# A change to a kernel

A Trainium2 kernel in raw Bass. Each change is traced through the code before it is run; then its result is given, and at the end why.

## The inputs

From the reference program:

~~~python
D_MODEL = 1024
BATCH = 1
SEQ = 512
DEPTH = 2
HEAD_DIM = 64
D_FF = 4 * D_MODEL
RMS_EPS = 1e-6
RWKV_HEADS = 8
RWKV_WIDTH = RWKV_HEADS * HEAD_DIM
RWKV_DECAY_LORA = 64
RWKV_A_LORA = 64
RWKV_GATE_LORA = 128
RWKV_GN_EPS = 6.4e-4
RWKV_SIZES = (RWKV_WIDTH, RWKV_WIDTH, RWKV_WIDTH, RWKV_DECAY_LORA, RWKV_A_LORA, RWKV_GATE_LORA)
RWKV_COLS = sum(RWKV_SIZES)
GDN_HEADS = 8
GDN_WIDTH = GDN_HEADS * HEAD_DIM
GDN_CONV = 4
GDN_CHUNK = 64
GDN_SIZES = (3 * GDN_WIDTH, GDN_HEADS, GDN_HEADS, GDN_WIDTH)
GDN_COLS = sum(GDN_SIZES)
EVEN_COLS = RWKV_COLS + GDN_COLS
EVEN_MIX_WIDTH = RWKV_WIDTH + GDN_WIDTH
DSA_HEADS = 8
DSA_KV_HEADS = 2
DSA_GROUP = DSA_HEADS // DSA_KV_HEADS
DSA_WIDTH = DSA_HEADS * HEAD_DIM
IDX_HEADS = 8
IDX_DIM = 64
DSA_TOPK_MAX = 256
DSA_Q_BLOCK = 128
MOBA_HEADS = 8
MOBA_WIDTH = MOBA_HEADS * HEAD_DIM
MOBA_BLOCK = 256
MOBA_TOPK = 3
MOBA_Q_BLOCK = 32
ODD_COLS = sum(ODD_SIZES)
ODD_MIX_WIDTH = DSA_WIDTH + MOBA_WIDTH
~~~

The reference program's inputs, by name, type and shape:

~~~text
x: float32 [1, 512, 1024]
norm1_g: float32 [2, 1024]
norm2_g: float32 [2, 1024]
mlp_w1: float32 [2, 1024, 4096]
mlp_w2: float32 [2, 4096, 1024]
ev_w_in: float32 [1, 1024, 3856]
ev_w_out: float32 [1, 1024, 1024]
rwkv_mu: float32 [1, 1792]
rwkv_w0: float32 [1, 512]
rwkv_w2: float32 [1, 64, 512]
rwkv_a0: float32 [1, 512]
rwkv_a2: float32 [1, 64, 512]
rwkv_g2: float32 [1, 128, 512]
rwkv_k_k: float32 [1, 512]
rwkv_k_a: float32 [1, 512]
rwkv_r_k: float32 [1, 8, 64]
rwkv_lnx_w: float32 [1, 512]
rwkv_lnx_b: float32 [1, 512]
gdn_conv_w: float32 [1, 4, 1536]
gdn_a_log: float32 [1, 8]
gdn_dt_bias: float32 [1, 8]
gdn_norm_w: float32 [1, 64]
od_w_in: float32 [1, 1024, 2888]
od_w_out: float32 [1, 1024, 1024]
dsa_q_norm: float32 [1, 64]
dsa_k_norm: float32 [1, 64]
idx_k_ln_w: float32 [1, 64]
idx_k_ln_b: float32 [1, 64]
moba_q_norm: float32 [1, 64]
moba_k_norm: float32 [1, 64]
~~~

## The kernel

This version passes the check below. Parts that the changes do not touch are left out, as marked.

~~~python
from contextlib import ExitStack, contextmanager
import numpy as np
import concourse.bass as bass
from concourse import mybir
F32 = mybir.dt.float32
F32R = mybir.dt.float32r
I32 = mybir.dt.int32
ALU = mybir.AluOpType
ACT = mybir.ActivationFunctionType
AX = mybir.AxisListType
P = 128
SEQ = 512
D = 1024
DFF = 4096
HD = 64
KT = D // P
TT = SEQ // P
W = SEQ
NH = 8
# ... lines 20 to 29 left out
RWKV_COLS = 1792
GDN_QKV = RWKV_COLS
GDN_BA = RWKV_COLS + 3 * 512
GDN_Z = GDN_BA + 2 * NH
# ... lines 34 to 64 left out
def trunk_kernel(nc, a, out):
    ctx = ExitStack()
    with ctx:
# ... lines 68 to 82 left out
        AH, AL, HL, HH = (parts(n_, 1, KT, W)[:, 0] for n_ in ("a_hi", "a_lo", "h_lo", "h_hi"))
        WH, WL = parts("w_hi", 2, KT, USLOT), parts("w_lo", 2, KT, USLOT)
        ps = ctx.enter_context(nc.psum_tensor("ps", [P, 8, 512], F32))
        bank = [ps[:, i, :] for i in range(8)]
# ... lines 87 to 99 left out
        def wide(x):
            return x.rearrange("p n w -> p (n w)")
# ... lines 102 to 144 left out
        R, K, V = (grid(o_rkv + i * 4 * W, 4, W) for i in range(3))
        GQ, GK, GV = (grid(o_gqkv + i * 4 * W, 4, W) for i in range(3))
        Z, KK, B, G, BON = (grid(o, 4, W) for o in (o_z, o_kk, o_b, o_g, o_bon))
        CUM = flat(o_cum, 4 * NC * CW).rearrange("p (c k t) -> p c k t", c=4, k=NC)
# ... lines 149 to 159 left out
        SQ_KK, SQ_GQ = ([x[:, c, :] for c in range(4)] for x in (GV, Z))
# ... lines 161 to 190 left out
        RBM, GRK, RK, MKV = ([of_tokens(x, s) for s in range(TT)] for x in (V, GV, B, K))
# ... lines 192 to 197 left out
        SCORE = grid(o_score, 3, W)
        DIST = flat(o_merge, W)
        o_bias = PARTS
        BIASW = P * TT * (TT + 1) // 2
        BIAS = grid(o_bias, 2, BIASW)
        o_att = o_bias + 2 * BIASW
        SQ1, SQK = [grid(o_att, 4, W), grid(o_att + 4 * W, 4, W)], grid(o_att + 9 * W, 2, W)
        RT = grid(o_att, 4, W)
        o_wh1, o_wl1 = PARTS + 4 * KT * W + KT * USLOT, PARTS + 4 * KT * W + 3 * KT * USLOT
        PT = [[grid(o_att, TT, W), grid(o_att + TT * W, TT, W)], [grid(o_wh1, TT, W), grid(o_wl1, TT, W)]]
        assert o_att + (2 * TT + 2) * W <= PARTS + 2 * KT * W
        ZB = [grid(o, 2, W) for o in (o_att + 2 * TT * W, o_ring + 16 * W, o_ring + 18 * W, o_score,
                                      o_score + 2 * W)]
        assert o_score + 4 * W <= PARTS
        NZ = len(ZB)
        OUTT = grid(work, TT, D)
        at = dict(norm1=0, norm2=16, mu=32, w0=46, a0=50, k_k=54, k_a=58, r_k=62, lnx_w=66,
                  lnx_b=70, conv=74)
        NPC = 122
        GDNN, DQN, DKN, LNW, LNB, MQN, MKN = range(7)
        def pc(name, i):
            return PC[:, at[name] + i:at[name] + i + 1]
        def pc2(i):
            return PC2[:, i:i + 1]
        def bias_off(i):
            return P * i * (i + 1) // 2
        bank_filled, bank_read = sem("bank_filled"), sem("bank_read")
# ... lines 225 to 232 stand in the diff
            readers += [by_] * n_
        PQ = len(readers)
        def p_reads(q):
# ... lines 236 to 243 stand in the diff
        q_k, q_ik, q_v, q_iq, q_ikm, q_ikv, q_mv = 145, 147, 148, 150, 154, 159, [155, 160]
        q_idx, q_dq, q_k2n, q_mq, q_dqn, q_mk, q_mqn, q_mkn = (
            164, 188, 192, 194, 198, 202, 206, 210)
        q_fin = 287
        VIW = P + NH
        u_out, u_mlp, u_kv, u_iq, u_mv, u_dq, u_mqk = [0, 48], [4, 52], 36, 38, 40, 42, 44
        (dma_gain, dma_par, dma_late, dma_out, ident, consts, squares, rms, h_ready, topk_rounds,
         pads_zero, lora_shifted, lora_act, conv_out, conv_used, kk_ready, sq_grp, rs_grp, bonus_in, gate_in, gate_ln,
         glog_ready, gcum_ready, l0_dve, l0_act, mix_ready, h1_ready, h_hi, h_lo, mix_hi, mix_lo, hi_ready,
         lo_ready, h1_sq, h1_hi, sq_sum, p_filled, pw_hi, pw_lo, p_hi, p_lo, token_sq, diag_ready) = (sem(n) for n in (
             "dma_gain dma_par dma_late dma_out ident consts squares rms h_ready topk_rounds "
             "pads_zero lora_shifted lora_act conv_out conv_used kk_ready sq_grp rs_grp bonus_in gate_in gate_ln "
             "glog_ready gcum_ready l0_dve l0_act mix_ready h1_ready h_hi h_lo mix_hi mix_lo hi_ready "
             "lo_ready h1_sq h1_hi sq_sum p_filled pw_hi pw_lo p_hi p_lo token_sq diag_ready").split())
        dma_x, p_read = [sem("dma_x0"), sem("dma_x1")], [sem("p_read_dve"), sem("p_read_act")]
        pr_full = [sem("pr_full0"), sem("pr_full1")]
        raw_full = [sem("raw_full0"), sem("raw_full1")]
        act_step, dve_step, pool_step = sem("act_step"), sem("dve_step"), sem("pool_step")
        (f_grow, f_kt, f_vr, f_vg, f_btok, f_ktok, f_kk, f_bd, f_kd, f_mkv, f_ks, f_u, f_y,
         f_qs, f_sr, f_sg, f_or, f_og, f_tr, f_tg) = (sem(n) for n in (
             "f_grow f_kt f_vr f_vg f_btok f_ktok f_kk f_bd f_kd f_mkv f_ks f_u f_y "
             "f_qs f_sr f_sg f_or f_og f_tr f_tg").split())
        (e_diff, e_dn, e_up, e_ra, e_kb, e_gtri, e_dsub, e_dt, r_kt, r_vr, r_vg, r_btok, r_ktok,
         r_kk, r_lt, r_rbm, r_kd, r_mkv, r_x1, r_ks, r_u, r_y, r_rs, e_state, e_og, e_oc,
         e_sqg, e_sqr, e_var, e_ln, e_rstd, e_on, r_tr, r_tg) = (sem(n) for n in (
             "e_diff e_dn e_up e_ra e_kb e_gtri e_dsub e_dt r_kt r_vr r_vg r_btok r_ktok "
             "r_kk r_lt r_rbm r_kd r_mkv r_x1 r_ks r_u r_y r_rs e_state e_og e_oc "
# ... lines 271 to 295 left out
        def _(sp):
# ... lines 297 to 316 left out
            for u, (_, _, col, w) in enumerate(tiles):
# ... lines 318 to 370 left out
        def _(pe):
# ... lines 372 to 379 left out
            def products(o, pairs, waits=None):
                n_ = len(pairs)
# ... lines 382 to 386 left out
                for i_, (k, wh, wl, xh, xl) in enumerate(pairs):
                    if waits is not None:
                        waits[1](k)
                    mm = pe.matmul(o, wh, xl, start=False, stop=(i_ == n_ - 1))
                return mm
            def bank_of(q):
                if q >= 8:
                    pe.wait_ge(p_read[readers[q - 8]], p_reads(q - 8))
                return bank[q % 8]
            def tile(u):
                w = tiles[u][3]
                o = bank_of(tile_q[u])
                pe.wait_ge(pw_lo, u + 1)
                products(o[0:w, :], [(k, PWH[:, u % 3, k, 0:w], PWL[:, u % 3, k, 0:w], PH[:, k, :], PL[:, k, :])
                                     for k in range(KT)]).then_inc(p_filled, 1)
            def first_tiles():
                o = [bank_of(tile_q[u]) for u in range(2)]
# ... lines 404 to 409 left out
                for u in range(2):
                    for k in range(KT):
                        pe.wait_ge(p_read[0], p_reads(pq["x"] + k))
                        mm = pe.matmul(o[u], PWH[:, u, k, :], PL[:, k, :], start=False, stop=(k == KT - 1))
                    mm.then_inc(p_filled, 1)
            def head_sums0(name, squared):
                for c in range(4):
                    pe.matmul(bank_of(pq[name] + c), HEADS2, squared[c], start=True, stop=True).then_inc(p_filled, 1)
            pe.wait_ge(ident, 1)
            pe.wait_ge(dma_gain, 32)
            pe.transpose(bank_of(pq["par0"])[:, 0:32], PR[0:32, :], IDENT[0:32, 0:32]).then_inc(p_filled, 1)
            for k in range(KT):
                if k % 4 == 0:
                    pe.wait_ge(dma_x[k // 4], 16)
                o = bank_of(pq["x"] + k)
# ... lines 425 to 428 left out
            o = bank_of(pq["norm"])
# ... lines 430 to 433 left out
            o = bank_of(pq["par1"])
# ... lines 435 to 439 left out
            o = bank_of(pq["abt"])
            pe.wait_ge(p_read[0], p_reads(pq["ab"]))
            for i in range(TT):
                mm = pe.transpose(o[:, 16 * i:16 * i + 16], ABF[0:16, i * P:(i + 1) * P], IDENT[0:16, 0:16])
            mm.then_inc(p_filled, 1)
            for u in range(4, 7):
                tile(u)
            pe.wait_ge(lora_act, 1)
            pe.wait_ge(dma_late, 16 * 5)
            for c in range(4):
                for i, part in enumerate(HALVES):
                    pe.matmul(bank_of(pq["wa"] + 2 * c + i), LW2[part, c * P:(c + 1) * P], WA[part, :],
                              start=True, stop=True).then_inc(p_filled, 1)
            pe.wait_ge(lora_act, 2)
            for c in range(4):
                pe.matmul(bank_of(pq["g"] + c), G2[:, c * P:(c + 1) * P], GD,
                          start=True, stop=True).then_inc(p_filled, 1)
            for u in range(7, 15):
                tile(u)
            o = bank_of(pq["cum"])
            pe.wait_ge(glog_ready, 1)
            pe.matmul(o[:, 0:32], INCL, wide(GLOG), start=True, stop=True)
            pe.matmul(o[:, 32:64], HEADS2, wide(GLOG), start=True, stop=True)
            for part in HALVES:
                for i, rows in enumerate(HALVES):
                    mm = pe.matmul(o[part, 64 + 32 * i:96 + 32 * i], HEADS2[:, rows], wide(GLOG),
                                   start=True, stop=True)
            mm.then_inc(p_filled, 1)
            for u in range(15, 19):
                tile(u)
            pe.wait_ge(sq_grp, 1)
# ... lines 471 to 481 stand in the diff
            for u in range(27, 31):
                tile(u)
            pe.wait_ge(l0_dve, 1)
            pe.wait_ge(l0_act, 1)
            pe.wait_ge(p_read[0], p_reads(pq["Z"]))
            def turn(b, src, done):
                for j in range(PAIRS):
                    mm = pe.transpose(bank[b][:, j * P:(j + 1) * P], src[:, j, :], IDENT)
                mm.then_inc(done, 1)
            def toks(s, k):
                return slice(s * P + k * HD, s * P + (k + 1) * HD)
            def head_products(s, b, lhs, span, done):
                two = span.rearrange("p (a n) -> p a n", a=2)
                for j in range(PAIRS):
                    for k, first in ((0, 0), (1, 0), (0, 1), (1, 1)):
                        p = k ^ first
                        part = HALVES[p]
                        at = j * W + s * P + k * HD
                        mm = pe.matmul(ps[HALVES[k], b + p, j * P:(j + 1) * P].rearrange("p (a t) -> p a t", a=2),
                                       lhs[part, j, toks(s, k)], two[part, :, at:at + HD], start=True, stop=True)
                mm.then_inc(done, 1)
            def both_halves(b, mats, vals, start):
                for h_ in range(NH):
                    j, q = h_ // 2, h_ % 2
                    for part in HALVES:
                        mm = pe.matmul(ps[part, b, h_ * HD:(h_ + 1) * HD], mats[part, j, q, :], vals[part, j, q, :],
                                       start=(start and h_ == 0), stop=True, skip_group_check=True)
# ... lines 509 to 524 left out
            def turned_inputs(s):
# ... lines 526 to 530 left out
                turn(3, here(GK, s), f_kt)
                turn(0, here(V, s), f_vr)
                turn(1, here(GV, s), f_vg)
            def scaled_inputs(s):
# ... lines 535 to 541 left out
                head_products(s, 0, GK, QC_KC, f_kk)
# ... lines 543 to 555 left out
            def below_blocks(s, lev):
                n = 2 * LAST * s + 2 * lev
                for g, (lt, ti) in enumerate(((LTR, TIR), (LTG, TIG))):
                    pe.wait_ge(inv_t, n + (2 if lev == 0 else g + 1))
                    both_halves(g, lt, ti, True).then_inc(inv_x, 1)
            def joined_blocks(s, lev):
                n = 2 * LAST * s + 2 * lev
                for g, (qi, xm) in enumerate(((QIR, XMR), (QIG, XMG))):
                    pe.wait_ge(inv_xm, n + g + 1)
                    if lev == 0:
                        pe.wait_ge(inv_q0, 2 * s + 2)
                    else:
                        pe.wait_ge(inv_q, 2 * (LAST - 1) * s + 2 * (lev - 1) + g + 1)
                    if lev < LAST - 1:
# ... lines 570 to 572 left out
            def state_reads(s, k):
                c = 2 * s + k
                pe.wait_ge(e_state, c + 1)
                by_state(s, k, 0, KK, SR)
                by_state(s, k, 4 * HD, GK, SG).then_inc(f_ks, 1)
            def solved(s, k):
                c = 2 * s + k
                if k == 0 and s > 0:
                    pe.wait_ge(r_tr, s)
                    pe.wait_ge(r_tg, s)
                pe.wait_ge(inv_done, 2 * s + 2)
                pe.wait_ge(r_x1, c + 1)
                one_half(k, 6, QIR[s % 2], X1R).then_inc(f_u, 1)
                pe.wait_ge(r_ks, c + 1)
                one_half(k, 7, QIG[s % 2], VG[s % 2]).then_inc(f_y, 1)
                by_state(s, k, 0, R, SR)
                by_state(s, k, 4 * HD, GQ, SG).then_inc(f_qs, 1)
            def state_sums(s, k):
                c, part = 2 * s + k, HALVES[k]
                pe.wait_ge(r_rs, c + 1)
                def outer(b, lhs, rhs, start):
                    for j in range(PAIRS):
                        for p in range(2):
                            mm = pe.matmul(ps[HALVES[p], b, j * HD:(j + 1) * HD], lhs[part, j, p, :],
                                           rhs[part, j, p, :], start=(start and j == 0), stop=True,
                                           skip_group_check=True)
                    return mm
                outer(4, KTOK[s % 2], VR[s % 2], True)
                pe.wait_ge(r_u, c + 1)
                outer(4, BTOK[s % 2], UN, False).then_inc(f_sr, 1)
# ... lines 603 to 608 stand in the diff
            def turned_out(s):
                pe.wait_ge(e_on, 2 * s + 1)
                turn(6, OR.rearrange("p j q v -> p j (q v)"), f_tr)
                pe.wait_ge(e_on, 2 * s + 2)
                turn(7, OG.rearrange("p j q v -> p j (q v)"), f_tg)
            for s in range(TT + 1):
                m, ahead, behind = s - 1, s < TT, s > 0
                if ahead:
                    turned_inputs(s)
                if behind:
                    state_reads(m, 0)
                if ahead:
                    scaled_inputs(s)
                if behind:
                    solved(m, 0)
                if ahead:
                    lower_products(s)
                if behind:
                    state_sums(m, 0)
                if ahead:
                    key_products(s)
                    key_values(s)
                if behind:
                    state_reads(m, 1)
                if behind:
                    solved(m, 1)
# ... lines 635 to 642 stand in the diff
                        below_blocks(s, lev)
                        joined_blocks(s, lev)
                    below_blocks(s, LAST - 1)
                if behind:
# ... lines 647 to 653 stand in the diff
            pe.sem_inc(bank_filled, Q0)
            def split_unit(u, q, xh, xl, dyn_u=0, dyn_q=0, waits=None):
                pe.wait_ge(lo_ready, dyn_u + (u + 1))
                for b in range(2):
                    cols = slice(b * P, (b + 1) * P)
                    products(take(q + b, dyn_q)[:, :],
                             [(k, WH[:, u % 2, k, cols], WL[:, u % 2, k, cols], xh[:, k, :], xl[:, k, :])
                              for k in range(KT)], waits if b == 0 else None).then_inc(bank_filled, 1)
            def normed_split(n):
                return (lambda k: pe.wait_ge(h_hi, KT * (n - 1) + k + 1),
                        lambda k: pe.wait_ge(h_lo, KT * (n - 1) + k + 1))
            def mlp(l):
                def quarter(i, first):
                    for v in range(first, 4):
                        split_unit(u_mlp[l] + v, q_m1[l] + 2 * v, AH, AL, i * 8, i * 16)
                    hidden = (lambda k: pe.wait_ge(h1_hi, i * 8 + (32 * l + k + 1)),
                              lambda k: pe.wait_ge(h1_ready, i * 8 + (32 * l + 4 + k + 1)))
                    for v in range(4):
                        split_unit(u_mlp[l] + 4 + v, q_m2[l] + 2 * v, HH, HL, i * 8, i * 16,
                                   hidden if v == 0 else None)
                n, u = 2 * l + 1, u_mlp[l]
                pe.wait_ge(lo_ready, u + 1)
                sums, tile0, tile1 = take(q_norm[n]), take(q_m1[l]), take(q_m1[l] + 1)
                for k in range(KT):
                    pe.wait_ge(h_hi, KT * (n - 1) + k + 1)
                    for b, o in enumerate((tile0, tile1)):
                        cols = slice(b * P, (b + 1) * P)
# ... lines 681 to 810 left out
        def _(act):
# ... lines 812 to 834 left out
            def weight_hi(u, dyn=0, q_done=None, dyn_q=0):
                act.wait_ge(raw_full[u % 2], dyn + raw_count(u))
                if q_done is not None:
                    filled(q_done, dyn_q)
                w = unit_cols(u)
                act.activation(WH[:, u % 2, :, 0:w], RAW[:, u % 2, :, 0:w], ACT.Copy).then_inc(hi_ready, 1)
            def h_split(n):
                for k in range(KT):
                    act.wait_ge(h_ready, k + 1)
                    act.activation(HH[:, k, :], SQ[n][:, k, :], ACT.Copy).then_inc(h_hi, 1)
            def tile_hi(u):
                w = tiles[u][3]
                act.wait_ge(pr_full[u % 2], 16 * (u // 2 + 1))
                if u >= 3:
                    act.wait_ge(p_filled, tile_q[u - 3] + 1)
                act.activation(PWH[:, u % 3, :, 0:w], PRAW[:, u % 2, :, 0:w], ACT.Copy).then_inc(pw_hi, 1)
            def inverse_norm(name, squared):
                q = pq[name]
                for c in range(4):
                    act.wait_ge(p_filled, q + c + 1)
                    act.activation(squared[c], bank[(q + c) % 8], ACT.Ln, bias=1e-6).then_inc(p_read[1], 1)
                act.wait_ge(p_read[1], p_reads(q + 3))
                for c in range(4):
                    last = act.activation(squared[c], squared[c], ACT.Exp, scale=-0.5)
                last.then_inc(rs_grp, 1)
            def squares0(x, squared):
                for c in range(4):
# ... lines 862 to 868 stand in the diff
            for k in range(KT):
                act.wait_ge(p_filled, pq["x"] + k + 1)
                act.activation(PH[:, k, :], bank[(pq["x"] + k) % 8], ACT.Copy, scale=pc("norm1", k)).then_inc(p_hi, 1)
                if k == 3:
                    tile_hi(1)
            for i in range(TT):
                act.activation(JUNK, XIN[:, i, :], ACT.Square, accum_out=SSQ[:, i:i + 1]).then_inc(token_sq, 1)
                act.wait_ge(token_sq, i + 1)
            tile_hi(2)
            q = pq["norm"]
            act.wait_ge(p_filled, q + 1)
            act.activation(RS[0], bank[q % 8], ACT.Ln, bias=RMS_EPS, scale=1.0 / D).then_inc(p_read[1], 1)
            act.wait_ge(p_read[1], p_reads(q))
            act.activation(RS[0], RS[0], ACT.Exp, scale=-0.5).then_inc(rms, 1)
            act.wait_ge(dma_late, 16 * 5)
            act.activation(NEA, ALOG, ACT.Exp)
            for x in range(len(tiles)):
                if x + 3 < len(tiles):
                    tile_hi(x + 3)
                if x == 1:
                    act.wait_ge(p_read[0], p_reads(pq["lora0"]))
                    act.activation(WA[0:HD, :], WA[0:HD, :], ACT.Tanh).then_inc(lora_act, 1)
                if x == 2:
                    act.wait_ge(p_read[0], p_reads(pq["lora1"]))
                    act.activation(GD, GD, ACT.Sigmoid).then_inc(lora_act, 1)
                if x == 4:
                    act.wait_ge(gate_in, 1)
                    act.activation(BETA, AB[:, :, 0:NH], ACT.Sigmoid)
                    t.link(act.activation(wide(GLOG), wide(GTMP), ACT.Abs))
                    t.link(act.activation(wide(GLOG), wide(GLOG), ACT.Exp, scale=-1.0))
                    act.activation(wide(GLOG), wide(GLOG), ACT.Ln, bias=1.0).then_inc(gate_ln, 1)
                if x == 6:
                    for c in range(4):
                        for i, (dst, bias) in enumerate(((BON, "w0"), (B, "a0"))):
                            q = pq["wa"] + 2 * c + i
                            act.wait_ge(p_filled, q + 1)
                            act.activation(dst[:, c, :], bank[q % 8], ACT.Sigmoid, bias=pc(bias, c))\
                               .then_inc(p_read[1], 1)
                if x == 7:
                    for c in range(4):
                        q = pq["g"] + c
                        act.wait_ge(p_filled, q + 1)
                        act.activation(G[:, c, :], bank[q % 8], ACT.Copy).then_inc(p_read[1], 1)
# ... lines 912 to 914 left out
                if x == 15:
                    act.wait_ge(gcum_ready, 2)
                    act.activation(wide(EG), wide(GCUM), ACT.Exp)
                    act.activation(wide(EREST), wide(EREST), ACT.Exp)
                    for p, part in enumerate(HALVES):
                        for k in range(2):
                            last = act.activation(ESTATE[part, :, k::2], bank[pq["cum"] % 8][part, 64 + 32 * k:96 + 32 * k]
                                                  .rearrange("p (c j q) -> p j c q", c=TT, q=2)[:, :, :, p], ACT.Exp)
                    last.then_inc(p_read[1], 1)
# ... lines 924 to 926 left out
                if x == 19:
                    silu0(3)
                    act.wait_ge(conv_used, 4)
                    squares0(GQ, SQ_GQ)
                    inverse_norm("kk", SQ_KK)
                if x == 23:
                    silu0(7)
                    act.wait_ge(conv_used, 8)
                    squares0(GK, SQ_GK)
                    inverse_norm("gq", SQ_GQ)
                if x == 26:
                    inverse_norm("gk", SQ_GK)
# ... lines 939 to 968 left out
            def solved(s, k):
                c, part = 2 * s + k, HALVES[k]
                act.wait_ge(f_u, c + 1)
                act.activation(flat4(UN)[part, :], ps[part, 6, :], ACT.Copy, scale=-1.0).then_inc(r_u, 1)
                act.wait_ge(f_y, c + 1)
                act.activation(flat4(VN)[part, :], ps[part, 7, :], ACT.Copy).then_inc(r_y, 1)
                act.wait_ge(f_qs, c + 1)
                act.activation(RQ[part, :, :], ps[part, 4:6, :], ACT.Copy).then_inc(r_rs, 1)
            def below_blocks(s, lev):
                for g, xm in enumerate((XMR, XMG)):
                    act.wait_ge(inv_x, 2 * LAST * s + 2 * lev + g + 1)
# ... lines 980 to 990 left out
            def turned_out(s):
                rows = slice(s * P, (s + 1) * P)
                act.wait_ge(f_tr, s + 1)
                for j in range(4):
                    last = act.activation(R[:, j, rows], bank[6][:, j * P:(j + 1) * P], ACT.Identity,
# ... lines 996 to 998 left out
                act.activation(GQ[:, :, rows], bank[7].rearrange("p (j t) -> p j t", j=4),
                               ACT.Copy, scale=pc2(GDNN)).then_inc(r_tg, 1)
            decays(0)
            for c in range(4):
                act.wait_ge(p_read[0], p_reads(pq["Z"] + c))
                act.activation(Z[:, c, :], Z[:, c, :], ACT.Silu).then_inc(conv_used, 1)
            for s in range(TT + 1):
                m, ahead, behind = s - 1, s < TT, s > 0
                if ahead:
                    token_rows(s)
                if behind:
                    solved(m, 0)
                if ahead:
                    lower_rows(s)
                    key_values(s)
                if behind:
                    solved(m, 1)
                if ahead:
# ... lines 1017 to 1020 left out
                if ahead:
                    below_blocks(s, 2)
                if behind:
                    out_squares(m)
                if ahead:
                    below_blocks(s, 3)
                if behind:
# ... lines 1028 to 1030 left out
                if ahead:
                    below_blocks(s, 4)
                if behind:
# ... lines 1034 to 1054 left out
            for k in range(KT):
                act.wait_ge(mix_ready, 2 * TT - 1 if k < 4 else 2 * TT)
                act.activation(HH[:, k, :], (R if k < 4 else GQ)[:, k % 4, :], ACT.Copy).then_inc(mix_hi, 1)
# ... lines 1058 to 1068 left out
            for v in range(2):
# ... lines 1070 to 1074 left out
                act.activation(IW[:, 2 * v:2 * v + 2, :],
                               src(q_v + v)[:, 0:2 * VIW].rearrange("p (i c) -> p i c", i=2)[:, :, P:VIW],
                               ACT.Copy, scale=float(NH) ** -0.5).then_inc(bank_read, 1)
# ... lines 1078 to 1105 left out
            for i in range(1, TT):
                for hh in range(NH):
# ... lines 1108 to 1110 left out
                    act.activation(RT[:, u % 4, 0:P * (i + 1)], src(q_idx + u)[:, 0:P * (i + 1)],
                                   ACT.Relu, scale=float(HD) ** -0.5).then_inc(bank_read, 1)
# ... lines 1113 to 1173 left out
        def _(dve):
# ... lines 1175 to 1184 left out
            def read0(ins, q):
                ins.then_inc(p_read[0], 1)
                dve.wait_ge(p_read[0], p_reads(q))
            read0(dve.tensor_copy(PC[:, 0:32], filled0(pq["par0"])[:, 0:32]), pq["par0"])
            for k in range(KT):
                o = bank[(pq["x"] + k) % 8]
                dve.wait_ge(p_hi, k + 1)
                dve.tensor_copy(XT[:, k, :], o)
                dve.scalar_tensor_tensor(out=PL[:, k, :], in0=o, scalar=pc("norm1", k), in1=as_f32(PH[:, k, :]),
                                         op0=mul, op1=sub).then_inc(p_read[0], 1)
# ... lines 1195 to 1198 left out
            def normed(name, c):
                q = pq[name] + c
# ... lines 1201 to 1212 left out
            def convolved(name, c, i):
                q, o = normed(name, c)
                dst = GQKV[:, i, :]
                t.link(dve.tensor_scalar(dst, o, pc("conv", 36 + i), None, mul))
                for back in range(1, 4):
                    ins = dve.scalar_tensor_tensor(out=dst[:, back:W], in0=o[:, 0:W - back],
                                                   scalar=pc("conv", 12 * (3 - back) + i),
                                                   in1=dst[:, back:W], op0=mul, op1=add)
                    if back < 3:
                        t.link(ins)
                ins.then_inc(p_read[0], 1)
            q = pq["par1"]
# ... lines 1225 to 1229 left out
            for i, col in enumerate((DQN, MQN)):
                dve.tensor_scalar(QW[:, i:i + 1], pc2(col), float(HD) ** -0.5, None, mul)
            for c, dst in enumerate((WA, GD)):
                _, ins = shifted(dst, "lora%d" % c, 0, 12 + c)
                ins.then_inc(p_read[0], 1)
            read0(dve.tensor_copy(VAR[:, 0:1], PC[:, 0:1]), q)
            q = pq["ab"]
            read0(dve.tensor_tensor(ABF[0:16, :], filled0(q)[0:16, :], RS[0][0:16, :], mul), q)
            shifted_tile(K, "K0", 0, 0, 4)
            q = pq["abt"]
            read0(dve.tensor_copy(wide(AB), filled0(q)[:, 0:64]), q)
# ... lines 1241 to 1250 left out
            t.link(dve.scalar_tensor_tensor(out=wide(GTMP), in0=wide(GTMP), scalar=0.0, in1=wide(GLOG),
# ... lines 1252 to 1255 left out
            for c in range(4):
                cum = CUM[:, c, :, :].rearrange("p k t -> p (k t)")
                dve.wait_ge(p_read[1], p_reads(pq["wa"] + 2 * c))
                t.link(dve.tensor_scalar(CUM[:, c, :, 1:CW],
                                         BON[:, c, :].rearrange("p (k t) -> p k t", k=NC),
                                         -float(np.exp(-0.5)), None, mul))
                t.link(dve.tensor_tensor_scan(cum, SCANM, cum, 0.0, mul, add))
            for c in range(4):
                shifted_tile(R, "R", 0, c, 0)
            dve.wait_ge(p_read[1], p_reads(pq["wa"] + 7))
            for c in range(4):
                tmp = GK[:, c, :]
                t.step(dve.tensor_scalar(tmp, B[:, c, :], pc("k_a", c), OMKA[:, c:c + 1], mul, add))
            for c in range(4):
                if c == 0:
                    t.settle()
                t.step(dve.tensor_tensor(K[:, c, :], K[:, c, :], GK[:, c, :], mul))
            t.settle()
            for c in range(4):
                dve.scalar_tensor_tensor(out=BON[:, c, :], in0=R[:, c, :], scalar=pc("r_k", c),
                                         in1=K[:, c, :], op0=mul, op1=mul).then_inc(bonus_in, 1)
            for c in range(4):
                shifted_tile(V, "V", 0, c, 8)
            o = filled0(pq["cum"])
            t.link(dve.tensor_copy(wide(GCUM), o[:, 0:32]))
            dve.tensor_tensor(wide(EREST), o[:, 32:64], wide(GCUM), sub).then_inc(gcum_ready, 1)
            t.link(dve.tensor_tensor(FSTATE.unsqueeze(3), CUM[:, :, :, CH:CW], CUM[:, :, :, CH // 2:CH // 2 + 1], sub))
            dve.tensor_tensor(FSTATE[:, :, 0:NC - 1].unsqueeze(3), FSTATE[:, :, 0:NC - 1].unsqueeze(3),
                              CUM[:, :, 1:NC, CH // 2:CH // 2 + 1], add).then_inc(gcum_ready, 1)
            for c in range(4):
                convolved("GQ", c, c)
            for c in range(4):
                convolved("GK", c, 4 + c)
                if c == 0:
                    dve.wait_ge(rs_grp, 1)
                    t.link(dve.tensor_tensor(wide(KK), wide(KK), wide(GV), mul))
# ... lines 1292 to 1306 stand in the diff
            dve.wait_ge(conv_used, 12)
            t.link(ins)
            dve.tensor_copy(VAR[:, 0:1], PC[:, 0:1]).then_inc(l0_dve, 1)
            def gated_inputs():
                for c in range(4):
                    q = pq["Z"] + c
                    read0(dve.tensor_tensor(Z[:, c, :], filled0(q), RS[0], mul), q)
                dve.wait_ge(p_read[1], sum(readers))
                dve.sem_inc(bank_read, Q0)
            def norm(n):
                dst = SQ[n]
                dve.wait_ge(rms, n + 1)
                for k in range(KT):
                    g = pc("norm1", (n // 2) * KT + k)
                    dve.scalar_tensor_tensor(out=dst[:, k, :], in0=XT[:, k, :], scalar=g, in1=RS[n],
                                             op0=mul, op1=mul).then_inc(h_ready, 1)
                for k in range(KT):
                    dve.wait_ge(h_hi, KT * (n - 1) + k + 1)
                    dve.tensor_tensor(HL[:, k, :], dst[:, k, :], as_f32(HH[:, k, :]), sub).then_inc(h_lo, 1)
            def mask(m):
                return m.unsqueeze(1).unsqueeze(1).broadcast_to([P, PAIRS, 2, HD])
            def per_head(x, s, n=HD, part=slice(0, P)):
                y = x[part, s, :].rearrange("p (j q) -> p j q", q=2)
                return y.unsqueeze(3).broadcast_to([part.stop - part.start, PAIRS, 2, n])
            def per_state(x, c):
                return x[:, :, c:c + 1].broadcast_to([P, PAIRS, HD])
            def product_of(b, w):
# ... lines 1334 to 1342 left out
            def scaled_rows(s):
                r, kk = of_tokens(R, s), of_tokens(KK, s)
                dve.wait_ge(e_up, s + 1)
                dve.tensor_tensor(r, r, EUP[:, :, :, 1:CW], mul)
                dve.tensor_tensor(kk, kk, EUP[:, :, :, 0:CH], mul).then_inc(e_ra, 1)
# ... lines 1348 to 1380 left out
            def joined_blocks(s, lev):
                n = 2 * LAST * s + 2 * lev
                inner = lev < LAST - 1
                for g, x in enumerate((TIR, TIG) if inner else (QIR[s % 2], QIG[s % 2])):
                    dve.wait_ge(inv_y, n + g + 1)
                    dve.copy_predicated(x, blocks(MERGE[:, lev + 1, :]), by_head(bank[g]))\
# ... lines 1387 to 1402 left out
            def state_sums(s, k):
# ... lines 1404 to 1408 left out
                dve.tensor_tensor(SG, SG, ps[:, 5, 0:4 * HD].rearrange("p (j v) -> p j v", j=PAIRS), add)\
                   .then_inc(e_state, 1)
# ... lines 1411 to 1437 left out
            def mixed(s):
                rows = slice(s * P, (s + 1) * P)
                r, gq = R[:, :, rows], GQ[:, :, rows]
                dve.wait_ge(r_tr, s + 1)
                t.link(dve.tensor_tensor(r, r, BON[:, :, rows], add))
                dve.tensor_tensor(r, r, G[:, :, rows], mul).then_inc(mix_ready, 1)
                dve.wait_ge(r_tg, s + 1)
                dve.tensor_tensor(gq, gq, Z[:, :, rows], mul).then_inc(mix_ready, 1)
            decay_steps(0)
            scaled_rows(0)
            gated_inputs()
            for s in range(TT + 1):
                m, ahead, behind = s - 1, s < TT, s > 0
                if ahead:
                    row_decays(s)
                if behind:
                    state_reads(m, 0)
                if ahead:
                    gated_products(s)
                if behind:
                    solved(m, 0)
                if ahead:
                    lower_products(s)
                if behind:
                    state_sums(m, 0)
                if ahead:
                    key_products(s)
                if behind:
# ... lines 1466 to 1476 stand in the diff
                if behind:
                    chunk_out(m)
                if s < TT - 1:
                    decay_steps(s + 1)
                if ahead:
                    joined_blocks(s, 2)
                if behind:
                    out_var(m)
                if ahead:
                    joined_blocks(s, 3)
                if behind:
                    out_scaled(m)
                if s < TT - 1:
                    scaled_rows(s + 1)
                if ahead:
                    joined_blocks(s, 4)
                if behind:
                    mixed(m)
            for k in range(KT):
                dve.wait_ge(mix_hi, k + 1)
                dve.tensor_tensor(HL[:, k, :], (R if k < 4 else GQ)[:, k % 4, :], as_f32(HH[:, k, :]), sub)\
                   .then_inc(mix_lo, 1)
            def add_square(n, k):
                dve.wait_ge(squares, KT * (n - 1) + k + 1)
                if k > 1:
                    dve.wait_ge(sq_sum, (KT - 1) * (n - 1) + k - 1)
                dve.tensor_tensor(SQ[n][:, 0, :], SQ[n][:, 0, :], SQ[n][:, k, :], add).then_inc(sq_sum, 1)
# ... lines 1504 to 1604 left out
            for n, (lo, wgt, rs) in enumerate(((0, QW[:, 0:1], SQ1[0]), (4, QW[:, 1:2], SQ1[1]),
                                               (12, pc2(MKN), SQ1[0]))):
                dve.wait_ge(n_rs, n + 3)
                dve.scalar_tensor_tensor(out=wide(L1[:, lo:lo + 4, :]), in0=wide(L1[:, lo:lo + 4, :]),
                                         scalar=wgt, in1=wide(rs), op0=mul, op1=mul).then_inc(n_used, 1)
# ... lines 1610 to 1649 left out
        @block.gpsimd
        def _(pool):
            t = Tally(pool, pool_step)
            mul = ALU.mult
            FULL = grid(o_kk, LEVELS, P)
            def select(x, base, pattern, cm, fill, op=ALU.is_ge):
                t.link(pool.affine_select(out=x, in_=x, pattern=pattern, compare_op=op, fill=fill,
                                          base=base, channel_multiplier=cm))
            t.step(pool.memset(IDENT, 0.0))
            t.step(pool.memset(ONES, 1.0))
            t.step(pool.memset(INCL, 1.0))
            t.step(pool.memset(HEADS2, 0.0))
            t.step(pool.memset(wide(FULL), 0.0))
            t.step(pool.memset(SCANM, 1.0))
            t.settle()
            pool.affine_select(out=IDENT, in_=IDENT, pattern=[[-1, P]], compare_op=ALU.not_equal, fill=1.0,
                               base=0, channel_multiplier=1).then_inc(ident, 1)
            pool.wait_ge(ident, 1)
            def tile_lo(u):
                w = tiles[u][3]
                pool.wait_ge(pw_hi, u + 1)
                pool.tensor_tensor(PWL[:, u % 3, :, 0:w], PRAW[:, u % 2, :, 0:w], as_f32(PWH[:, u % 3, :, 0:w]),
                                   ALU.subtract).then_inc(pw_lo, 1)
            for u in range(3):
                tile_lo(u)
            select(INCL, 0, [[1, P]], -1, 0.0)
            t.link(pool.memset(INCL[0:HD, HD:P], 0.0))
# ... lines 1677 to 1692 stand in the diff
            t.settle()
            pool.memset(wide(M8), 0.0).then_inc(consts, 1)
            pool.wait_ge(consts, 1)
            for part in HALVES:
                t.link(pool.tensor_copy(MERGE[part], FULL[part, :, part]))
                t.link(pool.tensor_copy(INCLC[part], INCL[part, part]))
                t.link(pool.tensor_copy(EYEC[part], IDENT[part, part]))
            t.link(pool.tensor_tensor(STRICTC, INCLC, EYEC, ALU.subtract))
            pool.memset(NMX, 0.0).then_inc(pads_zero, 1)
            def of_heads(x):
                return x.unsqueeze(1).unsqueeze(1).broadcast_to([P, PAIRS, 2, HD])
            def gate_rows(s):
                if s > 0:
                    pool.wait_ge(f_grow, s)
                g = GLOG[:, s, :].rearrange("p (j q) -> p j q", q=2).unsqueeze(3).broadcast_to([P, PAIRS, 2, HD])
                pool.tensor_tensor(GTRI, of_heads(INCLC), g, mul).then_inc(e_gtri, 1)
            def scaled_rows(s):
                k, b = of_tokens(K, s), of_tokens(B, s)
# ... lines 1711 to 1717 stand in the diff
            scaled_rows(0)
            for s in range(TT):
                if s == 1:
                    pool.memset(SR, 0.0)
                    pool.memset(SG, 0.0).then_inc(e_state, 1)
                for g, qi in enumerate((QIG, QIR)):
                    pool.wait_ge(inv_m, 2 * s + g + 1)
                    pool.tensor_tensor(qi[s % 2], qi[s % 2], of_heads(EYEC), ALU.add).then_inc(inv_q0, 1)
                if s < TT - 1:
                    gate_rows(s + 1)
                    scaled_rows(s + 1)
            def weight_lo(u, dyn=0):
                pool.wait_ge(hi_ready, dyn + (u + 1))
                w = unit_cols(u)
                pool.tensor_tensor(WL[:, u % 2, :, 0:w], RAW[:, u % 2, :, 0:w],
                                   as_f32(WH[:, u % 2, :, 0:w]), ALU.subtract)\
                    .then_inc(lo_ready, 1)
            def weights(first, last):
                with pool.Fori(0, (last - first) // 2) as i:
                    weight_lo(first, i * 2)
                    weight_lo(first + 1, i * 2)
            weights(0, 2)
            weights(2, u_kv)
            t.link(pool.iota(DIST.bitcast(I32), [[-1, W]], base=W - P, channel_multiplier=1))
            t.link(pool.tensor_copy(DIST, DIST.bitcast(I32)))
            pool.affine_select(out=DIST, in_=DIST, pattern=[[-1, W]], compare_op=ALU.is_ge, fill=FAR,
                               base=W - P, channel_multiplier=1).then_inc(dist_ready, 1)
# ... lines 1745 to 1784 left out
~~~

## The check

Each version is built for the chip and then run in the instruction-level simulator with its race detector on. The run must end, and the outputs must be finite and agree with the reference within bounds. A version can fail by a data race, a semaphore race, a deadlock, NaN or inf, wrong values, a read of memory that it has not written, or a refusal by the build. The simulator fills memory that was never written with NaN and refuses most reads of bytes that still belong to an earlier tile. The race detector takes semaphore waits and drains, with what follows from them, as order. Queue order serves between TensorE's matmuls and transposes, except in the row-tile case below; on another engine it does not order a compute instruction's write after an earlier compute instruction's read, whatever the distance. It also counts as data races, when nothing orders them, two engines on one PSUM bank and 32-partition quadrant, reads included; two matmuls from different row tiles of one tiling mode into one bank and quadrant; and two Pool instructions in which different Q7 cores both read or both write the same 16 partitions, the cores being counted from each operand's start partition. A wait on an engine's compute instruction covers its earlier compute instructions. Most reads of SBUF or PSUM bytes last written under another tensor's name are refused, padding included.

## Change 1, to the kernel above

~~~diff
--- before.py
+++ after.py
@@ -225,8 +225,8 @@
         Q0 = 71
         plan = (("par0", 1, 0), ("x", 8, 0), ("lora0", 1, 0), ("lora1", 1, 0), ("norm", 1, 1), ("par1", 1, 0),
                 ("ab", 1, 0), ("K0", 1, 0), ("abt", 1, 0), ("K1", 3, 0), ("wa", 8, 1), ("g", 4, 1), ("R", 4, 0),
-                ("V", 4, 0), ("cum", 1, 1), ("GQ", 4, 0), ("kk", 4, 1), ("GK", 4, 0), ("bon", 4, 0),
-                ("gq", 4, 1), ("GV", 4, 0), ("gk", 4, 1), ("Z", 4, 0))
+                ("V", 4, 0), ("cum", 1, 1), ("GQ", 4, 0), ("kk", 4, 1), ("GK", 4, 0), ("gq", 4, 1),
+                ("GV0", 1, 0), ("bon", 4, 0), ("GV1", 3, 0), ("gk", 4, 1), ("Z", 4, 0))
         pq, readers = {}, []
         for name_, n_, by_ in plan:
             pq[name_] = len(readers)
@@ -236,8 +236,10 @@
             return sum(r == readers[q] for r in readers[:q + 1])
         tiles = [("lora0", 0, 1536, P), ("lora1", 0, 1664, P), ("ab", 0, GDN_BA, 16), ("K0", 0, 512, P)]
         tiles += [("K1", c, 640 + c * P, P) for c in range(3)]
-        tiles += [(n_, c, o_ + c * P, P) for n_, o_ in (("R", 0), ("V", 1024), ("GQ", GDN_QKV), ("GK", GDN_QKV + 512),
-                                                       ("GV", GDN_QKV + 1024), ("Z", GDN_Z)) for c in range(4)]
+        tiles += [(n_, c, o_ + c * P, P) for n_, o_ in (("R", 0), ("V", 1024), ("GQ", GDN_QKV), ("GK", GDN_QKV + 512))
+              for c in range(4)]
+        tiles += [("GV0", 0, GDN_QKV + 1024, P)] + [("GV1", c, GDN_QKV + 1152 + c * P, P) for c in range(3)]
+        tiles += [("Z", c, GDN_Z + c * P, P) for c in range(4)]
         tile_q = [pq[n_] + c for n_, c, _, _ in tiles]
         q_out, q_m1, q_m2 = [71, 214], [80, 223], [88, 231]
         q_norm = [None, 79, 144, 222]
@@ -471,11 +473,12 @@
             head_sums0("kk", SQ_KK)
             for u in range(19, 23):
                 tile(u)
+            pe.wait_ge(sq_grp, 2)
+            head_sums0("gq", SQ_GQ)
+            tile(23)
             pe.wait_ge(bonus_in, 4)
             head_sums0("bon", [BON[:, c, :] for c in range(4)])
-            pe.wait_ge(sq_grp, 2)
-            head_sums0("gq", SQ_GQ)
-            for u in range(23, 27):
+            for u in range(24, 27):
                 tile(u)
             pe.wait_ge(sq_grp, 3)
             head_sums0("gk", SQ_GK)
@@ -603,6 +606,8 @@
                 pe.wait_ge(r_y, c + 1)
                 outer(5, KGT[s % 2], VN, True).then_inc(f_sg, 1)
             def chunk_out(s):
+                pe.wait_ge(r_u, 2 * s + 2)
+                pe.wait_ge(r_y, 2 * s + 2)
                 both_halves(6, RK[s], VR[s % 2], True)
                 both_halves(6, RBM[s], UN, False).then_inc(f_or, 1)
                 both_halves(7, GRK[s], VN, True).then_inc(f_og, 1)
@@ -635,8 +640,9 @@
                 if ahead:
                     below_blocks(s, 0)
                     joined_blocks(s, 0)
-                if behind:
+                if behind and ahead:
                     state_sums(m, 1)
+                if behind:
                     chunk_out(m)
                 if ahead:
                     for lev in range(1, LAST - 1):
@@ -647,7 +653,7 @@
                     turned_out(m)
                 if ahead:
                     joined_blocks(s, LAST - 1)
-            pe.wait_ge(e_state, 2 * TT + 1)
+            pe.wait_ge(e_state, 2 * TT)
             pe.wait_ge(r_tr, TT)
             pe.wait_ge(r_tg, TT)
             pe.wait_ge(bank_read, Q0)
@@ -862,7 +868,7 @@
                     last = act.activation(squared[c], x[:, c, :], ACT.Square)
                 last.then_inc(sq_grp, 1)
             def silu0(i):
-                act.wait_ge(p_read[0], p_reads(pq[("GQ", "GK", "GV")[i // 4]] + i % 4))
+                act.wait_ge(p_read[0], p_reads(tile_q[15 + i]))
                 act.activation(GQKV[:, i, :], GQKV[:, i, :], ACT.Silu).then_inc(conv_used, 1)
             tile_hi(0)
             act.wait_ge(p_read[0], p_reads(pq["par0"]))
@@ -1292,15 +1298,15 @@
                     t.step(dve.tensor_tensor(wide(B), wide(KK), wide(B), mul))
                     dve.wait_ge(l0_act, 1)
                     dve.tensor_tensor(wide(EREST), wide(EREST), wide(BETA), mul)
+            convolved("GV0", 0, 8)
             for c in range(4):
                 q = pq["bon"] + c
                 dve.tensor_tensor(BON[:, c, :], filled0(q), V[:, c, :], mul).then_inc(p_read[0], 1)
-            for c in range(4):
-                convolved("GV", c, 8 + c)
-                if c == 0:
-                    dve.wait_ge(rs_grp, 2)
-                    dve.scalar_tensor_tensor(out=wide(GQ), in0=wide(GQ), scalar=float(HD) ** -0.5,
-                                             in1=wide(Z), op0=mul, op1=mul)
+            dve.wait_ge(rs_grp, 2)
+            dve.scalar_tensor_tensor(out=wide(GQ), in0=wide(GQ), scalar=float(HD) ** -0.5,
+                                     in1=wide(Z), op0=mul, op1=mul)
+            for c in range(3):
+                convolved("GV1", c, 9 + c)
             dve.wait_ge(rs_grp, 3)
             for c in range(4):
                 ins = dve.tensor_tensor(GK[:, c, :], GK[:, c, :], SQ_GK[c], mul)
@@ -1466,11 +1472,11 @@
                     state_reads(m, 1)
                 if ahead:
                     first_inverse(s)
-                if behind:
+                if behind and ahead:
                     solved(m, 1)
                 if ahead:
                     joined_blocks(s, 0)
-                if behind:
+                if behind and ahead:
                     state_sums(m, 1)
                 if ahead:
                     joined_blocks(s, 1)
@@ -1677,16 +1683,20 @@
             for p in range(2):
                 t.link(pool.memset(HEADS2[p * HD:(p + 1) * HD, p * HD:(p + 1) * HD], 1.0))
             t.link(pool.memset(SCANM.rearrange("p (k t) -> p k t", k=NC)[:, :, 0:1], 0.0))
+            tile_lo(3)
             first = FULL[:, 0, :].rearrange("p (n q) -> p n q", q=2)[:, :, 1]
             t.link(pool.memset(first, -1.0))
             select(first, 0, [[-2, P // 2]], 1, 0.0, ALU.is_equal)
             for lev in range(1, LEVELS):
+                if lev == 3:
+                    tile_lo(4)
                 b = 1 << lev
                 last = int(lev == LEVELS - 1)
                 low = FULL[:, lev, :].rearrange("p (n q w) -> p n q w", q=2, w=b)[:, :, last, :]
                 t.link(pool.memset(low, 1.0))
                 select(low, 0 if last else -b, [[-2 * b, P // (2 * b)], [0, b]], 1, 0.0)
                 select(low, b - 1 if last else 2 * b - 1, [[2 * b, P // (2 * b)], [0, b]], -1, 0.0)
+            tile_lo(5)
             for g in range(16):
                 col = (g % 2) * NH + g // 2
                 t.step(pool.memset(SLOPE[:, col:col + 1], -float(np.float32(2.0) ** np.float32(-0.5 * (g + 1)))))
@@ -1711,7 +1721,7 @@
                 pool.wait_ge(e_dn, s + 1)
                 pool.tensor_tensor(b, b, EDN[:, :, :, 1:CW], mul)
                 pool.tensor_tensor(k, k, EDN[:, :, :, 1:CW], mul).then_inc(e_kb, 1)
-            for u in range(3, len(tiles)):
+            for u in range(6, len(tiles)):
                 tile_lo(u)
             pool.wait_ge(l0_dve, 1)
             gate_rows(0)
~~~

### Trace

1. Hunks in order.
 - `plan`: the queue becomes GK, gq, GV0, bon, GV1, gk, Z (banks `q % 8`).
 - `tiles`: GV is split into GV0 and GV1.
 - PE: `sq_grp` 2 and gq sums move before tile 23; bon sums follow it.
 - PE `chunk_out`: waits on `r_u` and `r_y`.
 - PE last trip: `state_sums(m, 1)` is skipped; the final `e_state` wait becomes 2*TT.
 - ACT `silu0`: waits by `tile_q[15 + i]`.
 - DVE: GV0 convolution, bon, GQ scaling, GV1.
 - DVE last trip: `solved(m, 1)` and `state_sums(m, 1)` are skipped.
 - Pool: `tile_lo(3)`, `(4)`, `(5)` move into the constant building.

2. Queue numbers. par0 0, x 1-8, lora 9-10, norm 11, par1 12, ab 13, K0 14, abt 15, K1 16-18, wa 19-26, g 27-30, R 31-34, V 35-38, cum 39, GQ 40-43, kk 44-47, GK 48-51. New: gq 52-55, GV0 56, bon 57-60, GV1 61-63, gk 64-67, Z 68-71. There are 72 entries while `Q0 = 71`. Both totals are as before, and Q0 is only the later counter's offset, with `sum(readers)` and the Z reads closing phase 0. No length changed.

3. Tiles. 0-6 are lora0, lora1, ab, K0, K1; R 7-10, V 11-14, GQ 15-18, GK 19-22, GV0 23, GV1 24-26, Z 27-30. GV1 columns are GDN_QKV+1152, +1280, +1408, the same columns as the old c=1..3. `tile_q[23]` = 56 and `tile_q[24..26]` = 61..63.

4. Do increments follow queue order? PE issues GK 48-51, gq 52-55, tile 23 (56), bon 57-60, tiles 24-26 (61-63), gk 64-67: `p_filled` matches. DVE reads GK, GV0, bon, GV1, Z: `p_read[0]` matches. ACT reads kk, gq, gk: `p_read[1]` matches. Every wait therefore names the intended read.

5. Can the new order lock? PE at `sq_grp` 2 has issued tile 22. ACT at x=19 first runs `tile_hi(22)`, which waits for `tile_q[19]+1` = 49, met by tile 19. It then runs `silu0(3)`, squares GQ and reads kk. Thus gq (52-55) finds banks 44-47 freed. Tile 23 needs `tile_hi(23)` at x=20 (count 50) and the DVE read of 48. ACT x=23 runs `tile_hi(26)`, waiting for 57, which tile 23 supplies before bon.

6. bon at q=60 reuses the bank of q=52, read by ACT `inverse_norm("gq")` at x=23. That needs counts 53-56 and `silu0(7)`, so DVE GK3 at q=51, which does not need bon. Tiles 24-26 need 53-55 read, also x=23. gk 64 needs GV0 read, 65-67 need bon read, and Z 68-71 need 60-63. DVE waits for `rs_grp` 2 after bon, and ACT gives it without needing GV1. No cycle appears here.

7. Operand lifetimes. GV0 writes `GQKV[:, 8]`, the bytes of `SQ_KK[0]`. Their last reader, `wide(KK) * wide(GV)`, stands under `t.link` inside the GK loop, before GV0. GQ scaling reads Z after `rs_grp` 2, whose Exp writes come first. BON is overwritten after the bon matmul's `p_filled`, so that read is complete. `SQ_GK` is now written after count 57 rather than 61; its address is left out, so an overlap with bon operands cannot be checked.

8. `normed` is partly left out. The visible name and channel pairs are right: GV0,0 to slot 8 and GV1,0..2 to slots 9..11. `silu0(8)` waits for q=56, and `silu0(9..11)` for 61..63, each the final convolution increment.

9. Pool moves. `tile_lo(3)` needs `pw_hi` 4, so ACT x=0 after norm. `tile_lo(4)` needs x=1. `tile_lo(5)` needs ACT x=2 after `p_filled` 14, and ACT x=1 first waits for the DVE lora0 read. Might those stages need `consts` or `pads_zero`, which Pool now gives later? ONES and IDENT are settled before `ident`. SCANM and the CUM scan lie after the K tiles. The visible norm and lora lines name neither semaphore; some lines between are left out.

10. PWL slots: tile 3 overwrites slot 0 after `tile_hi(3)` waited for `tile_q[0]+1`; 4 and 5 likewise wait for tiles 1 and 2. The operands start at partition 0, so each Q7 core keeps its own 16 partitions. The subtraction is still SBUF only. PRAW slots advance in the same u order.

11. FULL lies at `o_kk`, KK's bytes. Formerly tile 3 came after the MERGE copies that consume FULL; now K0 can reach DVE before them. Does K0 write KK? The printed call `shifted_tile(K, "K0", 0, 0, 4)` names K. Tile 6 still follows `pads_zero`, so anything written after K1's last tile is ordered after the copies through `pw_lo` and `p_filled`. The KK write itself is left out; if it follows K1, this edge closes it.

12. Tail counts. Pool gives `e_state` 1, and DVE now adds seven, giving 8 = 2*TT. The last `state_reads` waits for c+1 = 8. The old total of 9 was 2*TT+1. Nothing printed waits for 9.

13. PE `chunk_out` at s=3 waits for `r_u` 8 and `r_y` 8, which ACT `solved(3, 1)` still gives. Bank 6 was read before `r_u` and bank 7 before `r_y`, so both rewrites are safe; UN and VN are complete. On earlier trips these waits are already met by `state_sums`.

14. The dropped PE wait is `r_rs` 8, guarding banks 4 and 5. Their next PE use follows `r_tg` TT, an ACT increment after the RQ copy, so that is covered. RQ is also an SBUF value. Formerly `f_sr`, after `r_rs`, ordered DVE behind its last copy, while `f_or` now reaches only `r_y`. If DVE `chunk_out` reads RQ without its own `r_rs` wait, a race follows; its body is left out.

15. DVE `solved(m, 1)` is dropped on the last trip. Its body is left out. The dropped state has no later `state_reads`, so a body that only decays SR and SG loses nothing.

16. Weighing: queue order, bank reuse, the ACT/PE/DVE cycle and semaphore totals all close on printed lines. The riskiest access in printed code is PE's bank 6 and 7 rewrite on the last trip, closed by `pe.wait_ge(r_u, 2 * s + 2)` and `pe.wait_ge(r_y, 2 * s + 2)`. Among the open places are the RQ read, which would be a data race, and the KK bytes. No printed line establishes a fault, so the forecast is that it passes.

Verdict before the run: it passes the check (chance of passing: 66 in 100).

### Result

The version passed the check. It also gave the right result on a Trainium2 chip.

## Why change 1 passed

A near version failed with a data race:

~~~text
PsumBankConflict: PSUM bank conflict (core 0): PE WRITE(ps) and the earlier Activation READ(ps) both use PSUM bank 6, partitions 64-95, and nothing orders them: the earlier instruction is Activation instruction #251 and engine PE is only synchronized with Activation instructions through #250.
Prior Instruction I-8211 : ACT Activation wait:S[f_u]>=8 out=[dt.float32@lower_set+1821352:[[28224, 64], [1, 512]]] in=[dt.float32@ps_set+265216:[[4096, 64], [1, 512]], 0, -1, 0] func=ActivationFunctionType.Copy  update:S[r_u]++1
[cut]
~~~

From that version to this one:

~~~diff
--- before.py
+++ after.py
@@ -607,4 +607,6 @@
                 outer(5, KGT[s % 2], VN, True).then_inc(f_sg, 1)
             def chunk_out(s):
+                pe.wait_ge(r_u, 2 * s + 2)
+                pe.wait_ge(r_y, 2 * s + 2)
                 both_halves(6, RK[s], VR[s % 2], True)
                 both_halves(6, RBM[s], UN, False).then_inc(f_or, 1)
~~~

On the last trip of `for s in range(TT + 1)`, `s` is 4, so `if behind and ahead:` skips PE's `state_sums(m, 1)`. That call held `pe.wait_ge(r_rs, c + 1)`, `pe.wait_ge(r_u, c + 1)` and `pe.wait_ge(r_y, c + 1)` with c = 7; ACT gives `r_rs` after `r_u` and `r_y`, so that wait covers both reads too. They were the printed waits that put PE's `chunk_out` behind ACT's reads of banks 6 and 7 in `solved(3, 1)`. `chunk_out(3)` then rewrites bank 6 through `both_halves(6, RK[s], VR[s % 2], True)` and bank 7 through `both_halves(7, ...)`.

The near version lacks the two new waits. Its message names ACT's `wait:S[f_u]>=8` copy with `update:S[r_u]++1`, reading bank 6 from partition 64. That is `solved(3, 1)`. PE was ordered only through Activation instruction #250, and the reader is #251. In the passing version `pe.wait_ge(r_u, 2 * s + 2)` asks for 8, which exactly that copy supplies, and `pe.wait_ge(r_y, 2 * s + 2)` does the same for bank 7 and `VN`. The bank 7 race is likely without its wait, but the message shows none.

The deciding rule is the message's: two engines on one bank and quadrant need an order. The Trainium skill's PSUM page states the same hazard for the chip. In the kernel before the change, the waits in `state_sums(m, 1)` gave this protection on every trip.

The trace in hindsight. The forecast was right. Step 13 decided it: it names the last-trip rewrite of banks 6 and 7 and the waits for 8 that cover it, and step 16 ranks it as the riskiest access.

The recount gives 72 queue entries, gq at 52-55, GV0 at 56, and 1 + 7 = 8 for `e_state`.

Steps 7, 8, 9, 11, 14 and 15 rested partly on left-out lines. The simulator run settles their doubts for the checker: no race was reported on `RQ`, on KK's bytes or on `SQ_GK`, and dropping DVE's `solved(m, 1)` left the values right. The separate chip run gave the right result, which does not by itself prove every order.

To carry over. When a call is skipped on a loop's last trip, list the waits inside it and check that each later rewrite of the same PSUM banks still has a wait for the last read, here `r_u` and `r_y` at 8.
